# A change to a kernel

A Trainium2 kernel in raw Bass. Each change is traced through the code before it is run; then its result is given, and at the end why.

## The inputs

From the reference program:

~~~python
D_MODEL = 1024
BATCH = 1
SEQ = 256
DEPTH = 2
CHUNK = 64
Q_BLOCK = 128
N_A_LAYERS = DEPTH // 2
N_B_LAYERS = DEPTH - N_A_LAYERS
EPS = 1e-6
NEG = -1e30
A_HEADS = 16
A_HEAD_DIM = D_MODEL // A_HEADS
IDX_HEADS = 8
IDX_DIM = 64
TOPK_MAX = 256
A_IN_COLS = A_HEADS * A_HEAD_DIM + 2 * A_HEAD_DIM + IDX_HEADS * IDX_DIM + IDX_DIM + IDX_HEADS
N_BUCKETS = 32
MAX_DISTANCE = 128
B_HEADS = 16
QK_NOPE = 64
QK_ROPE = 32
QK_DIM = QK_NOPE + QK_ROPE
V_DIM = 64
KV_LORA = 256
Q_LORA = 384
ROPE_THETA = 10000.0
D_FF = 4 * D_MODEL
DEPTH_2 = 1
MLSTM_HEADS = 4
MLSTM_HEAD_DIM = D_MODEL // MLSTM_HEADS
MLSTM_WIDTH = MLSTM_HEADS * MLSTM_HEAD_DIM
MLSTM_CONV = 4
MLSTM_CHUNK = 128
ATTN_GROUPS = ((128, 1), (512, 4), (2048, 16))
ATTN_HEADS_PER_GROUP = 8
ATTN_HEAD_DIM = 64
ATTN_N_GROUPS = len(ATTN_GROUPS)
ATTN_HEADS = ATTN_N_GROUPS * ATTN_HEADS_PER_GROUP
ATTN_WIDTH = ATTN_HEADS * ATTN_HEAD_DIM
ATTN_OUT = ATTN_HEADS_PER_GROUP * ATTN_HEAD_DIM
ATTN_BLOCK = 128
def setup_inputs(seed=0):
    out = dict(first_inputs(seed))
    for name, value in second_inputs(seed + 1).items():
        if name != "x":
            out[name + "_2"] = value
    return out
def setup_inputs(seed=0):
    import zlib
    import numpy as np
    out = dict(_drawn_inputs(seed))
    spreads = {}
    factors = {'a_q_norm': 8.0,
     'a_k_norm': 8.0,
     'kv_norm': 8.0,
     'kv_lora_norm': 8.0,
     'k_norm': 8.0,
     'b_attn_norm': 8.0,
     'b_q_lora_norm': 8.0,
     'b_q_norm': 8.0,
     'norm_mix_g_2': 8.0,
     'conv_b_2': 200.0,
     'mlstm_norm_g_2': 47.006,
     'norm_ffn_g_2': 6.544,
     'rel_bias_2': 2.9,
     'norm_final_g_2': 20.171}
    for name, (base, spread) in spreads.items():
        noise = np.random.default_rng([zlib.crc32(name.encode()), seed]).standard_normal(out[name].shape)
        drawn = base * np.exp(spread * noise) if base else spread * noise
        out[name] = __import__('jax').numpy.asarray(drawn.astype(out[name].dtype))
    for name, factor in factors.items():
        out[name] = (out[name] * factor).astype(out[name].dtype)
    return out
~~~

## The kernel

This version passes the check below. Parts that the changes do not touch are left out, as marked.

~~~python
from contextlib import ExitStack
import math
import numpy as np
import concourse.bass as bass
from concourse import mybir
F32 = mybir.dt.float32
F32R = mybir.dt.float32r
BF16 = mybir.dt.bfloat16
ALU = mybir.AluOpType
ACT = mybir.ActivationFunctionType
AX = mybir.AxisListType.X
P = 128
SEQ = 256
NB = SEQ // P
D = 1024
KT = D // P
CHUNK = 64
EPS = 1e-6
# ... lines 19 to 24 left out
B_HEADS, NOPE, ROPE, V_DIM = 16, 64, 32, 64
QK_DIM = NOPE + ROPE
KV_LORA, Q_LORA = 256, 384
# ... lines 28 to 41 left out
N_RAW, N_SPLIT = 2, 3
SLOT = 2048
# ... lines 44 to 81 left out
def program(nc, t):
    ctx = ExitStack()
    def sb(name, shape, dt=F32):
        return ctx.enter_context(nc.sbuf_tensor(name, shape, dt))
    def sem(name):
        return ctx.enter_context(nc.semaphore(name))
    with ctx:
        sb("fill_front", [P, 96])
        raw = [sb(f"raw{i}", [P, SLOT]) for i in range(N_RAW)]
        whi = [sb(f"whi{i}", [P, SLOT], F32R) for i in range(N_SPLIT)]
        wlo = [sb(f"wlo{i}", [P, SLOT], F32R) for i in range(N_SPLIT)]
        hres = sb("hres", [P, NB, D])
# ... lines 94 to 96 left out
        landing = sb("landing", [P, 2 * SLOT])
# ... lines 98 to 114 left out
        down_raw = sb("down_raw", [P, 3072])
        with nc.sbuf_tensor("arena", [P, 20480], F32) as arena:
# ... lines 117 to 121 left out
        skew_a = nc.dram_tensor("skew_a", (16, P, SEQ), F32, kind="Internal")
        skew_c = nc.dram_tensor("skew_c", (24, P, SEQ), F32, kind="Internal")
        def area(at, *dims, rows=P):
            n = int(np.prod(dims))
            v = arena[0:rows, at:at + n]
            if len(dims) == 2:
                v = v.rearrange("p (a b) -> p a b", b=dims[1])
            if len(dims) == 3:
                v = v.rearrange("p (a b c) -> p a b c", b=dims[1], c=dims[2])
# ... lines 131 to 137 stand in the diff
            for n, e in enumerate(events):
                assert e not in done, e
                done[e] = (s, n + 1)
            return s
        chunks = []
        def add(name, loads, n, lo="pool", down=None):
            chunks.append({"name": name, "loads": loads, "n": n, "lo": lo, "down": down})
            return len(chunks) - 1
        def kview(w):
# ... lines 147 to 158 left out
        for j in range(2):
            for half in range(2):
                add(f"q{j}{'ab'[half]}", [(0, 4, 512, 0, 512, w_in[:, 4 * half:4 * half + 4, A_Q + 512 * j:A_Q + 512 * j + 512])],
                    SLOT, "dve" if j == half == 0 else "pool")
        for j in range(4):
            rows(f"wo{j}", kview(t["a_w_o"][0]), 2 * j, 2, D, lo="dve" if j == 3 else "pool")
# ... lines 165 to 167 left out
        def mlp_chunks(i):
# ... lines 169 to 174 left out
            for x, (kind, j) in enumerate(seq):
# ... lines 176 to 178 left out
                else:
                    rows(f"mlp{i}.d{j}", down[i], 2 * j, 2, D, lo=lo)
# ... lines 181 to 189 left out
        cols("ukv0", wukv, 0, 1024, k=2, lo="dve")
        cols("ukv1", wukv, 1024, 1024, k=2)
        for j in range(1, 4):
            cols(f"uq{j}", wuq, 384 * j, 384, k=3)
        for j in range(4):
            rows(f"bo{j}", kview(t["b_w_o"][0]), 2 * j, 2, D)
        mlp_chunks(1)
        def halves_of(name, j, c0):
            for half in range(2):
                add(f"{name}{j}{'ab'[half]}", [(0, 4, 512, 0, 512, w_in2[:, 4 * half:4 * half + 4, c0 + 512 * j:c0 + 512 * j + 512])],
                    SLOT, "pool" if (name, j) == ("vm", 0) else "dve")
# ... lines 201 to 220 left out
        for j in range(4):
            rows(f"co{j}", kview(t["w_out_2"][0]), 2 * j, 2, D, lo="dve")
# ... lines 223 to 227 left out
            seq += [("g", p + 1), ("u", p + 1), ("d", p)]
        seq.append(("d", NF - 1))
        for x, (kind, j) in enumerate(seq):
            lo = "pool" if x < 2 else "dve"
            if kind == "d":
                rows(f"ffn.d{j}", wd, 2 * j, 2, D, down=(2, j))
            else:
                cols(f"ffn.{kind}{j}", wg if kind == "g" else wu, STEP * j, STEP, lo=lo)
        NC = len(chunks)
# ... lines 237 to 245 stand in the diff
        prev_raw, prev_split = [None] * NC, [None] * NC
        last_raw, last_split = {}, {}
        n_ring, at_split, turn_of = 0, N_SPLIT - 1, None
        for c in range(NC):
            chunk = chunks[c]
# ... lines 251 to 257 stand in the diff
                if name == "ffn.g0":
                    turn_of = at_split + 1
                if name.startswith("ffn."):
                    j = int(name[5:])
                    at_split = (turn_of + ((0 if j == 0 else 2) if name[4] == "g" else (j + 1) % 2)) % N_SPLIT
                else:
                    at_split = (at_split + 1) % N_SPLIT
                split_of[c] = at_split
                prev_split[c] = last_split.get(at_split)
                last_split[at_split] = c
                low_n[chunk["lo"]] += 1
                low[c] = low_n[chunk["lo"]]
            prev_raw[c] = last_raw.get(raw_of[c])
            last_raw[raw_of[c]] = c
            count[raw_of[c]] += 16 * len(chunk["loads"])
            landed[c] = count[raw_of[c]]
        chunk_done = {}
        step_sem = sem("chunk_read")
# ... lines 276 to 280 left out
        full_sem = [sem(f"bank{b}_full") for b in range(8)]
        read_sem = [sem(f"bank{b}_read") for b in range(8)]
# ... lines 283 to 288 left out
        plan("norm_mean_ready", [f"{n}.ms{b}" for n in norms for b in range(2) if n not in ("A", "M0", "B", "M1")])
# ... lines 290 to 293 left out
        HI = sem("activation_high_ready")
# ... lines 295 to 307 left out
        s_const = sem("constants_landed")
        s_ident = sem("identity_landed")
        s_first = sem("first_weights_landed")
        plan("first_weights_high_ready", ["A.first"])
        s_vrow_pool = sem("vectors_landed_by_gpsimd")
        s_ones = sem("vector_rows_cleared")
        s_gain = sem("first_gain_landed")
        s_tab_const = sem("table_constants_landed")
        s_x = [sem(f"x_landed{b}") for b in range(NB)]
        s_tab = sem("tables_stored")
        s_skew = sem("bias_rows_shifted")
        s_toep_a = sem("bias_landed_a")
        s_toep = [sem(f"bias_landed{i}") for i in range(2)]
        s_out = sem("output_stored")
        s_fing = sem("final_gain_landed")
        act_step = sem("act_step")
        dve_step = sem("dve_step")
        pool_step = sem("pool_step")
        plan("constants_cast", ["cast"])
        plan("ones_written", ["ones"])
        plan("a_input_mean_ready", ["A.ms"])
# ... lines 329 to 332 left out
        plan("a_mean_ready", ["A.k.ms", "A.q.ms0", "A.q.ms1"])
# ... lines 334 to 347 left out
        plan("key_latent_summed", ["B.ckd"])
# ... lines 349 to 353 left out
        plan("query_sums_ready", [f"B.q.ms{j}" for j in (0, 3)])
# ... lines 355 to 386 left out
        up_full, half_done = sem("mlp_up_full"), sem("mlp_half_copied")
        sum_done = sem("mlp_halves_summed")
        sq_done, hhi_done, hlo_done = sem("mlp_square_done"), sem("mlp_high_done"), sem("mlp_low_done")
        down_done = sem("mlp_down_done")
        gu_full, silu_done = sem("ffn_gate_up_full"), sem("ffn_silu_done")
        gate_scaled = sem("ffn_gate_scaled")
        down_steps = {2: NF}
        hidden_step = sem("hidden_sums_step")
        hidden_high, hidden_low = sem("hidden_high_ready"), sem("hidden_low_ready")
        down_sum = sem("down_weight_sums_step")
        down_high_raw, down_high_sum = sem("down_weight_high_ready"), sem("down_sum_high_ready")
        down_low_raw, down_low_sum = sem("down_weight_low_ready"), sem("down_sum_low_ready")
        seven_done = sem("down_seven_read")
# ... lines 400 to 408 left out
        A = {"q": area(0, NB, 1024), "sq": area(2048, NB, 1024), "qT": area(4096, KT, SEQ),
             "qiT": area(6144, 4, SEQ), "kiT": area(7168, SEQ), "kvw": area(7424, NB, 200),
             "kid": area(7824, NB, 128), "kdup": area(8080, NB, 128), "kT": area(8336, SEQ),
             "score": area(8592, NB, SEQ), "P": area(9104, 4, 384), "PT": area(10640, 2, 384),
             "o": area(12304, 4, 512), "toep": area(14352, 16, SEQ)}
        vrows = area(14352, 2, P)
        lrow_a, lrow_c = area(14608, 512, rows=16), area(19472, 512, rows=24)
        one_hot_a, one_hot_c = area(15632, 512, rows=32), area(18448, 512, rows=32)
        off_c = area(18960, 512, rows=24)
        casts = area(19984, 2, P)
        relb = area(20240, 64, rows=32)
        half_buf, sum_buf, sqr_buf = area(4096, 2, 512), area(5120, 512), area(5632, 512)
        B = {"k": area(0, NB, 2048), "q": area(4096, NB, 2048), "v": area(8192, NB, 1024),
             "kT": area(10240, 16, SEQ), "qT": area(14336, 16, SEQ), "ckv": area(18432, NB, 288),
             "R": area(19008, NB, 2 * ROPE), "Ra": area(19136, NB, 2 * ROPE), "Rb": area(19264, NB, 2 * ROPE),
             "lsq": area(19392, 288), "zsq": area(10240, 3, SEQ), "ksq": area(16384, 2 * NB, 512), "qsq": area(19680, NB, 384), "lastsq": area(17408, NB, 384),
             "P": area(4096, 4, 384), "PT": area(6144, 2, 384), "o": area(0, 4, 512)}
        C = {"qa": area(0, 12, SEQ), "ka": area(3072, 12, SEQ), "qk": area(6144, 16, SEQ),
             "vm": area(10240, NB * M_HEADS, 257), "so": area(12296, NB, 1024),
             "hm": area(14344, NB, 1024),
             "acc": area(14344, 2, SEQ), "toep": area(16392, 2, GROUPS * SEQ),
             "gT": area(16392, 2, SEQ, rows=M_HEADS), "g": area(16904, 4, SEQ, rows=M_HEADS),
             "E": area(17928, 2, 384), "ST": area(19080, 2, 384),
             "va": area(6144, NB, 1536), "gate": area(10240, 16, SEQ), "P": area(17928, 2, 1152),
             "PT0": area(14344, 2, 768), "PT1": area(9216, 2, 384), "rd": area(15880, SEQ), "y": area(16136, SEQ),
             "junk": area(19464, SEQ),
             "pa": area(0, KT, SEQ), "m": area(2048, 2, 2 * SEQ)}
        neg_row = area(16904 + 2 * SEQ, SEQ + P, rows=M_HEADS)
        ones4 = area(18184, SEQ, rows=M_HEADS)
        down_hi = [down_split[:, 7168 * j:7168 * j + 3584] for j in range(2)]
# ... lines 439 to 445 stand in the diff
        hidden_lo = [xB_flat[:, 2048 * j + 1024:2048 * j + 2048] for j in range(2)]
        gate_buf, rs_row = area(18432, 512), area(18944, SEQ)
        fin_g = area(19456, D)
        fin = area(10240, NB, D)
        seven = {"M1": (4, 1, 0), "M2": (3, 3, 2), "M3": (2, 7, 1), "M4": (1, 2, 6),
                 "M5": (5, 4, 3), "M6": (6, 5, 5), "M7": (7, 6, 4)}
        SEVEN = ("M1", "M6", "M7", "M5", "M2", "M3", "M4")
        ss4, sd, rs, ms = st[:, 314:318], st[:, 2:4], st[:, 4:6], st[:, 0:2]
        spare = st[:, 320:321]
# ... lines 455 to 465 left out
        ckd, ckroot, cks = st[:, 480:484], st[:, 484:488], st[:, 488:490]
        rmean, kbase, qbase, csum = st[:, 490:492], st[:, 492:494], st[:, 494:496], st[:, 310:312]
# ... lines 468 to 479 left out
        const_loads = [(relb[:, 16:40], t["rel_bias_2"]), (one_hot_c, t["c_one_c"]), (off_c, t["c_off_c"]),
                       (casts[:, 0, :], t["c_chunk_mask"]), (casts[:, 1, :], t["c_later"]),
                       (pick_row[:, :], t["c_pick"]), (rope[:, :, :], t["c_rope"]),
                       (ropeg[:, :], t["k_norm"][NOPE:QK_DIM].partition_broadcast(P)), (turn_tab[:, :], t["c_turn"]),
# ... lines 484 to 494 left out
        vrow_loads += [(vrows[V_BK:V_BK + 1, 0, 0:NOPE], t["k_norm"][0:NOPE].unsqueeze(0)),
                       (vrows[V_BQ:V_BQ + 1, 0, 0:QK_DIM], t["b_q_norm"]),
                       (vrows[V_BQ:V_BQ + 1, 0, QK_DIM:P], t["b_q_norm"][:, NOPE:QK_DIM]),
# ... lines 498 to 504 left out
        def _(pe):
# ... lines 506 to 555 left out
            def down_products(c, xh, xl, start, stop, closing, skip=False, banks=(0, 1, 2, 3), quarters=(0, 1, 2, 3)):
                hi, lo = slot(c, 2, D)
# ... lines 558 to 566 left out
            def open_residual(tag):
                for b in range(4):
                    open_bank(f"{tag}.res{b}", res_banks.get(tag, (0, 1, 2, 3))[b])
            def residual_step(tag, j, x, ready, quarters=(0, 1, 2, 3)):
# ... lines 571 to 574 left out
                ins = down_products(c, lambda k, blk: x[:, 0, 2 * j + k, blk * P:blk * P + P],
                                    lambda k, blk: x[:, 1, 2 * j + k, blk * P:blk * P + P],
                                    j == 0, j == 3, names if j == 3 else None,
                                    banks=res_banks.get(tag, (0, 1, 2, 3)), quarters=quarters)
# ... lines 579 to 651 left out
            def seven_products(s, p, order, loop=None, start=False, closing=None, part=None):
                def count(at):
                    return along([at(x) for x in loop[0]], loop[1]) if loop else at(p)
                if part in (None, 0):
                    pe.wait_ge(down_low_raw, count(lambda x: whole_count(s, x)))
                    pe.wait_ge(down_low_sum, count(lambda x: sums_count(s, x)))
                    pe.wait_ge(hidden_low, count(lambda x: whole_count(s, x)))
# ... lines 659 to 667 left out
            def four_products(s, n):
# ... lines 669 to 671 left out
                wh, wl = [w[p % 2][:, 0:2 * D].rearrange("p (k n) -> p k n", n=D) for w in (down_hi, down_lo)]
# ... lines 673 to 972 left out
            def queries_b(j, banks, between=None):
                c = index[f"uq{j}"]
                hi, lo = slot(c, 3, 384)
                weights(c)
                for blk, b in enumerate(banks):
                    out = open_bank(f"uq{j}.{blk}", b)
                    for k in range(3):
                        ins = three(out[:, 0:384], cqT[:, 0, k, blk * P:blk * P + P], cqT[:, 1, k, blk * P:blk * P + P],
                                    hi[:, k, :], lo[:, k, :], k == 0, k == 2)
                    close_bank(ins, f"uq{j}.{blk}")
                    if between and blk == 0:
                        between()
                chunk_done[c] = full[f"uq{j}.1"]
# ... lines 986 to 1006 left out
            def keys_turned(us, banks):
                pe.wait_ge(*read[f"ukv{us[0] // 4}.3"])
                pe.wait_ge(*done[f"B.kr{us[0] // 4}"])
                for u, b in zip(us, banks):
                    heads_turned("k", u, b)
            def queries_turned(us, banks):
                for u, b in zip(us, banks):
                    wait_read(f"uq{u // 2}.1")
                    heads_turned("q", u, b)
            for nt in range(3):
                pe.wait_ge(*done[f"B.z{nt}.lo"])
            queries_b(0, (4, 5), latent_turned)
            for nt in range(3):
                wait_read(f"B.z{nt}")
            out = open_bank("B.zz", 2)
            for blk in range(NB):
                for nt in range(3):
                    ins = nc.tensor.matmul(out[:, blk:blk + 1], B["zsq"][:, nt, blk * P:blk * P + P], ones_sq[:, 0:1],
                                           start=nt == 0, stop=nt == 2)
            close_bank(ins, "B.zz")
            for k in range(2):
                wait_read(f"B.cT{k}")
            keys_values(0, (3, 6, 7, 2))
# ... lines 1030 to 1038 stand in the diff
            queries_turned((2, 3), (3, 6))
            queries_turned((4, 5), (0, 1))
            def logits_b(h):
                if h % 2 == 0:
                    wait_read(f"B.qT{h // 2}")
                    wait_read(f"B.kT{h // 2}")
                out = open_bank(f"B.h{h}.S", logit_bank[h % 4])
                for blk, c0, w in ((0, 0, 128), (1, 128, 256)):
                    nc.tensor.matmul(out[:, c0:c0 + w], B["qT"][:, h, blk * P:blk * P + P],
                                     B["kT"][:, h, 0:w], start=True, stop=False, skip_group_check=True)
# ... lines 1049 to 1051 left out
            def between_b(i):
                if i == 1:
                    queries_turned((6, 7), (6, 7))
# ... lines 1055 to 1272 left out
            def ffn_turn(p, loop=None, closing=None, cut_at=3):
                def count(at):
                    return along([at(x) for x in loop[0]], loop[1]) if loop else at(p)
                wide_step(f"g{p + 1}", 0, count(lambda x: low[index[f"ffn.g{x + 1}"]]), (hidden_step, count(free_up)))
                seven_products(2, p, SEVEN[:cut_at], loop, False, closing, 0)
                wide_step(f"u{p + 1}", 0, count(lambda x: low[index[f"ffn.u{x + 1}"]]),
                          (gate_scaled, count(lambda x: x + 2)))
# ... lines 1280 to 1289 left out
        def _(sp):
            for b in range(NB):
                sp.dma_start(hres[:, b, :], t["x"][0, b * P:b * P + P, :]).then_inc(s_x[b], 16)
            def load(c):
                for off, k, n, col, w, src in chunks[c]["loads"]:
                    dst = raw_bufs[raw_of[c]][:, off:off + k * n].rearrange("p (k n) -> p k n", n=n)
                    sp.dma_start(dst[:, :, col:col + w], src).then_inc(raw_sem[raw_of[c]], 16)
# ... lines 1297 to 1304 left out
            def static(c):
                if c in started:
                    return
                started.add(c)
                if chunks[c]["down"] == (2, 0):
                    sp.wait_ge(*full["pb1.1"])
                if chunks[c]["down"] == (2, 1):
                    sp.wait_ge(*done["C.m3.lo"])
                if prev_raw[c] is not None:
                    freed([c])
                load(c)
            def ring(cs, view, row0, is_down, r):
# ... lines 1317 to 1320 left out
                dst = raw_bufs[raw_of[c]]
                if is_down:
                    src = view[:, bass.ds(r * (2 * dj) + 2 * j0, 2), :]
                    dst = dst.rearrange("p (k n) -> p k n", n=D)
# ... lines 1325 to 1327 left out
                sp.dma_start(dst, src).then_inc(raw_sem[raw_of[c]], 16)
# ... lines 1329 to 1331 left out
            static(0)
            for dst, src in tab_loads:
                sp.dma_start(dst, src).then_inc(s_tab_const, 16)
            static(1)
            c = 2
            while c < NC:
                name = chunks[c]["name"]
                if name in ("mlp0.u0", "mlp1.u0"):
                    i = int(name[3])
                    for x in range(c, c + 7):
                        static(x)
# ... lines 1343 to 1348 left out
                    static(c + 31)
                    c += 32
                elif name == "ffn.g0":
                    static(index["ffn.d0"])
                    for x in range(3):
                        for kind in ("gu", "gud", "gu")[x]:
                            static(index[f"ffn.{kind}{x}"])
                    with sp.Fori(0, 4) as r:
                        for q in range(2):
                            for kind, view, first in (("d", wd, 2), ("g", wg, 3), ("u", wu, 3)):
                                js = [first + 2 * y + q for y in range(4)]
                                ring([index[f"ffn.{kind}{j}"] for j in js], view, js, kind == "d", r)
# ... lines 1361 to 1366 stand in the diff
                    c += 1
                    if name == "q1b":
                        for dst, src in const_loads:
                            sp.dma_start(dst, src).then_inc(s_const, 16)
            sp.wait_ge(*full["co.res3"])
            sp.dma_start(fin_g, t["norm_final_g_2"].partition_broadcast(P)).then_inc(s_fing, 16)
            for b, half in ((0, 0), (0, 1), (1, 0)):
                sp.wait_ge(*done[f"Z.out{b}{half}"])
                sp.dma_start(t["out"][0, b * P:b * P + P, 512 * half:512 * half + 512],
# ... lines 1376 to 1378 left out
        def _(pool):
# ... lines 1380 to 1383 left out
            def run(ins, then=None):
                if then is None:
                    n_pool[0] += 1
                    then = (pool_step, n_pool[0])
                ins.then_inc(then[0], 1)
                pool.wait_ge(*then)
# ... lines 1390 to 1414 left out
            def square_queries(j):
                for blk in range(NB):
# ... lines 1417 to 1419 left out
                    q = B["q"][:, blk, 512 * j:512 * j + 512].rearrange("p (h d) -> p h d", d=P)[:, :, 0:QK_DIM]
                    run(T(B["qsq"][:, blk, :].rearrange("p (h d) -> p h d", d=QK_DIM), q, q, ALU.mult), done[f"B.qsq{j}{blk}"])
# ... lines 1422 to 1427 left out
            for c in range(NC):
# ... lines 1429 to 1432 left out
                if chunks[c]["name"] == "ukv1":
                    rotate_key()
                if chunks[c]["name"] == "uq1":
# ... lines 1436 to 1447 left out
                for at in range(0, n, step):
                    ins = T(wlo[split_of[c]][:, at:at + step], raw_bufs[raw_of[c]][:, at:at + step],
# ... lines 1450 to 1457 left out
        def _(act):
            n_act = [0]
            def run(out, in_, func, then=None, **kw):
                ins = nc.scalar.activation(out, in_, func, **kw)
                if then is None:
                    n_act[0] += 1
                    then = (act_step, n_act[0])
                ins.then_inc(then[0], 1)
                act.wait_ge(*then)
            next_split = [0]
            def split_one(c, landed_value, done_pair):
                act.wait_ge(raw_sem[raw_of[c]], landed_value)
# ... lines 1470 to 1472 left out
                nc.scalar.activation(whi[split_of[c]][:, 0:n], raw_bufs[raw_of[c]][:, 0:n], ACT.Copy).then_inc(hi_sem, 1)
            def split_static(c):
                split_one(c, landed[c], None if prev_split[c] is None else chunk_done[prev_split[c]])
            def down_high(s, p, loop=None, parts=("raw", "sum")):
                def count(at):
                    return along([at(x) for x in loop[0]], loop[1]) if loop else at(p)
                c = down_chunk(s, p)
                if p == down_steps[s] - 1:
                    act.wait_ge(raw_sem[raw_of[c]], landed[c])
                    act.wait_ge(seven_done, sums_count(s, p - 2))
                    nc.scalar.activation(down_hi[p % 2][:, 0:SLOT], raw_bufs[raw_of[c]], ACT.Copy).then_inc(down_high_raw, 1)
                    return
                if "raw" in parts:
                    act.wait_ge(raw_sem[raw_of[c]], count(lambda x: landed[down_chunk(s, x)]))
                    if p >= 2:
                        act.wait_ge(seven_done, count(lambda x: sums_count(s, x - 2)))
                    nc.scalar.activation(down_hi[p % 2][:, 0:1536], raw_bufs[raw_of[c]][:, 512:SLOT],
                                         ACT.Copy).then_inc(down_high_raw, 1)
                if "sum" in parts:
                    act.wait_ge(down_sum, count(lambda x: 3 * sums_count(s, x)))
                    nc.scalar.activation(down_hi[p % 2][:, 1536:3584], wsum.rearrange("p a n -> p (a n)"),
                                         ACT.Copy).then_inc(down_high_sum, 1)
            def hidden_copy(s, p, loop=None):
                def count(at):
                    return along([at(x) for x in loop[0]], loop[1]) if loop else at(p)
                last = p == down_steps[s] - 1
                act.wait_ge(hidden_step, count(lambda x: hidden_count(s, x, 1 if last else 4)))
                if p >= 2:
                    act.wait_ge(seven_done, count(lambda x: sums_count(s, x - 2)))
# ... lines 1502 to 1506 left out
            def split_to(name_or_index):
                last = index[name_or_index] if isinstance(name_or_index, str) else name_or_index
                while next_split[0] <= min(last, NC - 1):
                    c = next_split[0]
                    if not chunks[c]["down"]:
                        split_static(c)
                    next_split[0] += 1
            def ahead(name):
                split_to(index[name] + 2)
# ... lines 1516 to 1525 left out
            def final_norm():
                run(spare, ident[:, 0:1], ACT.Sqrt)
                for b in range(NB):
# ... lines 1529 to 1532 left out
                    act.wait_ge(*done[f"Z.ms{b}"])
                    run(sd[:, b:b + 1], ss4[:, 2 * b:2 * b + 1], ACT.Sqrt, done[f"Z.sd{b}"],
                        bias=ms[:, b:b + 1], scale=1.0 / D)
                act.wait_ge(*done["Z.rs1"])
                run(fin[:, 1, 512:D], fin[:, 1, 512:D], ACT.Copy, done["Z.out11"], scale=rs[:, 1:2])
                act.dma_start(t["out"][0, P:SEQ, 512:D], fin[:, 1, 512:D]).then_inc(s_out, 16)
            def late_norm(n, tag, behind_high=None):
# ... lines 1540 to 1547 left out
                if behind_high is not None:
                    split_to(behind_high)
# ... lines 1550 to 1556 left out
            def mlp(i):
                n = f"M{i}"
                c0, b0 = first_of[f"mlp{i}"], i * NM
                split_to(c0 + 1)
# ... lines 1561 to 1571 left out
                def static(p):
                    a = c0 + 1 + 2 * p
                    step(b0 + p + 1, b0 + p + 1, p % 2, p % 3,
                         [(c, landed[c], chunk_done[prev_split[c]]) for c in (a + 1, a + 2)] if p < NM - 1 else None)
                for p in range(3):
                    static(p)
                with act.Fori(0, 2) as r:
                    for q in range(6):
                        ps_ = [3 + 6 * y + q for y in range(2)]
                        splits = []
                        for w in (1, 2):
                            cs = [c0 + 1 + 2 * p + w for p in ps_]
                            assert len({chunk_done[prev_split[c]][0] for c in cs}) == 1
                            splits.append((cs[0], along([landed[c] for c in cs], r),
# ... lines 1586 to 1589 left out
                static(NM - 1)
# ... lines 1591 to 1610 left out
            act.wait_ge(raw_sem[0], landed[0])
            nc.scalar.activation(whi[0][:, 800:1600], raw[0][:, 800:1600], ACT.Copy).then_inc(hi_sem, 1)
            next_split[0] = 1
            split_to("qi0")
# ... lines 1615 to 1620 left out
            act.wait_ge(*done["A.ms"])
            run(sd, ms, ACT.Sqrt, done["A.sd"])
            split_to("q0a")
            act.wait_ge(s_tab, 16)
            shift_rows(tab_a, skew_a, 16)
            act.wait_ge(*done["A.k.ms"])
# ... lines 1627 to 1638 left out
            split_to("q0b")
# ... lines 1640 to 1644 left out
            split_to("q1a")
            act.wait_ge(s_skew, 16)
            act.dma_start(A["toep"], skew_a.ap().rearrange("h p s -> p h s")).then_inc(s_toep_a, 16)
            split_to("q1b")
# ... lines 1649 to 1656 left out
            def query_root(j):
                act.wait_ge(*done[f"A.q.ms{j}"])
# ... lines 1659 to 1668 left out
            split_to("wo0")
# ... lines 1670 to 1677 left out
            def heads(L, tag, between, behind=0):
                split_at = {"A": {6: 1, 10: 2}, "B": {2: 0, 5: 1, 9: 2}}[L]
                for h in range(16):
                    between(h)
                    if h in split_at:
                        split_to(f"{tag}{split_at[h]}")
# ... lines 1684 to 1697 left out
                split_to(f"{tag}3")
# ... lines 1699 to 1711 left out
            split_to("dqb")
            run(spare, ident[:, 0:1], ACT.Sqrt)
            split_to("dkva")
            for g, (x, v) in enumerate(((xB, V_B), (xA, V_KV))):
                for k in range(KT):
# ... lines 1717 to 1725 left out
                    if g and k == 3:
                        split_to("dkvb")
# ... lines 1728 to 1735 left out
            def input_square(b):
                for i in (2 * b, 2 * b + 1):
                    run(b_junk, hres[:, b, (i % 2) * 512:(i % 2) * 512 + 512],
                        ACT.Square, done[f"B.ss{b}"] if i % 2 else None, accum_out=ss4[:, i:i + 1])
            def copy_queries(j, blk):
                act.wait_ge(*full[f"uq{j}.{blk}"])
                src = psum[:, bank[f"uq{j}.{blk}"], 0:384].rearrange("p (h d) -> p h d", d=QK_DIM)
                q = B["q"][:, blk, 512 * j:512 * j + 512].rearrange("p (h d) -> p h d", d=P)
                if j == 3:
                    run(B["lastsq"][:, blk, :], psum[:, bank[f"uq{j}.{blk}"], 0:384], ACT.Square, done[f"B.qsq3{blk}"])
                run(q[:, :, 0:QK_DIM], src, ACT.Copy)
                run(q[:, :, QK_DIM:P], src[:, :, NOPE:QK_DIM], ACT.Copy, read[f"uq{j}.{blk}"])
# ... lines 1748 to 1755 left out
            def key_root(g):
                act.wait_ge(*done[f"B.k.ms{g}"])
                v = khd[:, 16 * g:16 * g + 16]
                run(v, v, ACT.Sqrt, done[f"B.k.sd{g}"])
            def query_root_b(j):
                act.wait_ge(*done[f"B.q.ms{j}"])
                v = hd.rearrange("p (a h) -> p a h", h=16)[:, :, 4 * j:4 * j + 4]
                run(v, v, ACT.Sqrt, done[f"B.q.sd{j}"])
            def keys_turned(u):
                act.wait_ge(*full[f"B.kT{u}"])
                run(B["kT"][:, 2 * u:2 * u + 2, :], bank_view(f"B.kT{u}", B["kT"][:, 0:2, :]), ACT.Copy, read[f"B.kT{u}"],
                    scale=vec(V_BK))
            for nt in range(3):
                latent_high(nt)
# ... lines 1770 to 1781 stand in the diff
            split_to("ukv1")
            act.wait_ge(*done["B.ckd"])
            run(ckroot, ckd, ACT.Sqrt, done["B.ckroot"])
            copy_queries(0, 0)
            copy_queries(0, 1)
            split_to("uq1")
            act.wait_ge(*done["B.cks"])
            for i in range(4):
                keys_values(0, i)
            key_root(0)
            keys_values(1, 0)
# ... lines 1793 to 1807 stand in the diff
                keys_turned(u)
            act.wait_ge(*done["B.q.ms3"])
            v = hd.rearrange("p (a h) -> p a h", h=16)[:, :, 4:16]
            run(v, v, ACT.Sqrt, done["B.q.sd3"])
            keys_turned(7)
            run(spare, ident[:, 0:1], ACT.Exp)
            heads("B", "bo", lambda h: None, 2)
            mlp(1)
            split_to(index["vm0a"] + 1)
            run(spare, ident[:, 0:1], ACT.Sqrt)
            late_norm("C", "M1")
            for b in range(NB):
                act.wait_ge(*done[f"C.ms{b}"])
                run(sd[:, b:b + 1], ms[:, b:b + 1], ACT.Sqrt, done[f"C.sd{b}"])
            split_to("vm1a")
# ... lines 1823 to 1838 left out
            split_to("qm1")
            for c in range(8):
                at = index["qm0"] + 2 * c
                split_to(at + 3)
# ... lines 1843 to 1846 left out
                if c < 7:
                    split_to(at + 4)
# ... lines 1849 to 1859 left out
            split_to("qa0")
# ... lines 1861 to 1923 left out
            for i in range(4):
                at = index["g0"] + 2 * i
                split_to(at + 2)
# ... lines 1927 to 1935 left out
                split_to(at + 3)
            merge_gate(2)
            merge_gate(3)
            split_to("pa2")
            out_high_c(3)
            split_to("pb1")
# ... lines 1942 to 1946 left out
            split_to("co3")
            c0 = first_of["ffn"]
            down_high(2, 0, None, ("raw",))
            split_to(c0)
            down_high(2, 0, None, ("sum",))
            split_to(c0 + 1)
            late_norm("F", "co", c0 + 2)
            for b in range(NB):
                act.wait_ge(*done[f"F.ms{b}"])
                run(sd[:, b:b + 1], ms[:, b:b + 1], ACT.Sqrt, done[f"F.sd{b}"])
            split_to(c0 + 3)
            act.wait_ge(*full["F.rs"])
            run(rs_row, psum[:, bank["F.rs"], 0:SEQ], ACT.Copy, read["F.rs"])
            def count(at, p, loop):
# ... lines 1961 to 1963 left out
            def gate_silu(p, loop=None):
                act.wait_ge(gate_scaled, count(lambda x: x + 1, p, loop))
                nc.scalar.activation(gate_buf, gate_buf, ACT.Silu).then_inc(silu_done, 1)
            def split_loop(cs, r):
                pairs = [chunk_done[prev_split[c]] for c in cs]
                split_one(cs[0], along([landed[c] for c in cs], r), (pairs[0][0], along([v for _, v in pairs], r)))
# ... lines 1970 to 1996 left out
        def _(dve):
            n_dve = [0]
            V = nc.vector
            def run(ins, then=None):
                if then is None:
                    n_dve[0] += 1
                    then = (dve_step, n_dve[0])
                ins.then_inc(then[0], 1)
                dve.wait_ge(*then)
            def bk(name, c0, c1, rows_=P):
                return psum[0:rows_, bank[name], c0:c1]
            def low_part(c, hi_value=None):
                dve.wait_ge(hi_sem, high[c] if hi_value is None else hi_value)
                n = chunks[c]["n"]
                V.tensor_tensor(wlo[split_of[c]][:, 0:n], raw_bufs[raw_of[c]][:, 0:n], f(whi[split_of[c]][:, 0:n]),
                                ALU.subtract).then_inc(lo_sem["dve"], 1)
            def low_of(name):
                low_part(index[name])
# ... lines 2015 to 2025 left out
            def weight_sums(s, p, loop=None):
# ... lines 2027 to 2031 left out
                at = [landed[down_chunk(s, x)] for x in (loop[0] if loop else (p,))]
                dve.wait_ge(raw_sem[raw_of[c]], along(at, loop[1]) if loop else at[0])
                b = raw_bufs[raw_of[c]].rearrange("p (a n) -> p a n", n=512)
# ... lines 2035 to 2042 left out
            def raw_low(s, p, loop=None):
                at = [whole_count(s, x) for x in (loop[0] if loop else (p,))]
                dve.wait_ge(down_high_raw, along(at, loop[1]) if loop else at[0])
                a, n = (0, SLOT) if p == down_steps[s] - 1 else (512, 1536)
                V.tensor_tensor(down_lo[p % 2][:, 0:n], raw_bufs[N_RAW + p % 2][:, a:a + n], f(down_hi[p % 2][:, 0:n]),
# ... lines 2048 to 2081 left out
            def mean_square(n, b):
                dve.wait_ge(*done[f"{n}.ss{b}"])
                run(V.tensor_tensor(ms[:, b:b + 1], ss4[:, 2 * b:2 * b + 1], ss4[:, 2 * b + 1:2 * b + 2], ALU.add))
                run(V.tensor_scalar(ms[:, b:b + 1], ms[:, b:b + 1], 1.0 / D, EPS, ALU.mult, ALU.add),
                    done[f"{n}.ms{b}"] if n in ("C", "F") else None)
            def late_norm(n, tag, behind_low=None):
# ... lines 2088 to 2104 left out
                for b in range(NB):
                    if n != "F":
                        mean_square(n, b)
                    if n in ("C", "F"):
                        dve.wait_ge(*done[f"{n}.sd{b}"])
                        run(V.reciprocal(late_scale[:, b:b + 1], sd[:, b:b + 1]))
                        run(V.tensor_scalar(scales[:, b, :], ident[:, :], late_scale[:, b:b + 1], None, ALU.mult),
                            done[f"{n}.dg{b}"])
                    else:
                        run(V.reciprocal(late_scale[:, b:b + 1], ms[:, b:b + 1]))
            def final_norm():
                def mean(b):
                    dve.wait_ge(*done[f"Z.ss{b}"])
                    run(V.tensor_scalar(ms[:, b:b + 1], ss4[:, 2 * b + 1:2 * b + 2], 1.0 / D, EPS, ALU.mult, ALU.add),
                        done[f"Z.ms{b}"])
                def factor(b):
                    dve.wait_ge(*done[f"Z.sd{b}"])
                    run(V.reciprocal(rs[:, b:b + 1], sd[:, b:b + 1]), done["Z.rs1"] if b else None)
# ... lines 2123 to 2134 left out
                run(V.tensor_tensor(fin[:, 1, 512:D], hres[:, 1, 512:D], fin_g[:, 512:D], ALU.mult))
# ... lines 2136 to 2142 left out
            def mlp(i, before_it):
# ... lines 2144 to 2161 left out
                def static(p):
                    a = c0 + 1 + 2 * p
                    step(b0 + p + 1, b0 + p + 1, b0 + p if b0 + p else None, p % 2, p % 3, [(c, high[c]) for c in (a + 1, a + 2)] if p < NM - 1 else None)
                for p in range(3):
                    static(p)
# ... lines 2167 to 2172 left out
                static(NM - 1)
# ... lines 2174 to 2182 left out
            low_of("kvwi")
            low_of("qi0")
# ... lines 2185 to 2188 left out
            run(V.tensor_tensor(ms, ss4[:, 0::2], ss4[:, 1::2], ALU.add))
            run(V.tensor_scalar(ms, ms, 1.0 / D, EPS, ALU.mult, ALU.add), done["A.ms"])
            dve.wait_ge(*done["A.sd"])
            run(V.reciprocal(rs, sd), done["A.rs"])
            low_of("qi1")
# ... lines 2194 to 2206 left out
            run(V.tensor_scalar(hd[:, 0:2], hs[:, 0:2], 1.0 / A_DIM, EPS, ALU.mult, ALU.add), done["A.k.ms"])
            low_of("q0a")
            dve.wait_ge(*done["A.k.sd"])
            run(V.reciprocal(hr[:, 0:2], hd[:, 0:2]))
# ... lines 2211 to 2233 left out
            def query_mean(j):
                run(V.tensor_scalar(halves(hd, j), halves(hs, j), 1.0, A_DIM * EPS, ALU.mult, ALU.add), done[f"A.q.ms{j}"])
            def query_factor(j):
                dve.wait_ge(*done[f"A.q.sd{j}"])
                run(V.reciprocal(halves(hr, j), halves(hd, j)), done[f"A.q.rs{j}"])
# ... lines 2239 to 2255 left out
            def normed_out(L, g):
                S = A if L == "A" else B
                dve.wait_ge(*full[f"{L}.o{g}"])
                run(V.reciprocal(rden[:, g * 8:g * 8 + 8], den[:, g * 8:g * 8 + 8]))
# ... lines 2260 to 2267 left out
            def heads(L, row_min, between):
# ... lines 2269 to 2282 left out
                if L == "A":
                    low_of("wo3")
# ... lines 2285 to 2312 left out
            low_of("dqa")
# ... lines 2314 to 2319 left out
                    V.scalar_tensor_tensor(x[:, 1, k, :], psum[:, late_bank["B"][b], at:at + 256], vec(v + k),
                                           f(x[:, 0, k, :]), ALU.mult, ALU.subtract).then_inc(
                        (done[f"B.{'qk'[g]}lo{k}"] if g == 0 or k % 4 < 2 else read[f"B.xT{b}"])[0], 1)
            ckvT = xC[:, 0:1024].rearrange("p (s k n) -> p s k n", s=2, k=2)
            cqT = xC[:, 1024:2560].rearrange("p (s k n) -> p s k n", s=2, k=3)
            def latent_low(nt):
                dve.wait_ge(*done[f"B.z{nt}.hi"])
                run(V.scalar_tensor_tensor(cqT[:, 1, nt, :], bk(f"B.z{nt}", 0, SEQ), vec(V_LQ + nt), f(cqT[:, 0, nt, :]),
                                           ALU.mult, ALU.subtract), done[f"B.z{nt}.lo"])
            def input_mean(b):
                dve.wait_ge(*done[f"B.ss{b}"])
                run(V.tensor_tensor(ms[:, b:b + 1], ss4[:, 2 * b:2 * b + 1], ss4[:, 2 * b + 1:2 * b + 2], ALU.add))
# ... lines 2332 to 2343 stand in the diff
                    src = bk(f"B.dkv{blk}", c0, c1)
# ... lines 2345 to 2357 stand in the diff
            run(V.tensor_scalar(kbase, kbase, QK_DIM * EPS, None, ALU.add))
            run(V.tensor_tensor(kbase, kbase, ckd[:, 0:2], ALU.mult))
            dve.wait_ge(*full["B.zz"])
            run(V.scalar_tensor_tensor(qbase, bk("B.zz", 0, 2), EPS * QK_DIM / Q_LORA, qbase, ALU.mult, ALU.add), read["B.zz"])
            def query_sums(j):
                for blk in range(NB):
                    dve.wait_ge(*done[f"B.qsq{j}{blk}"])
                    c = blk * 16 + 4 * j
                    run(V.tensor_reduce(hs[:, c:c + 4], B["lastsq" if j == 3 else "qsq"][:, blk, :].rearrange("p (h d) -> p h d", d=QK_DIM),
                                        AX, ALU.add), done[f"B.qsum{j}{blk}"])
            def query_means(j, n=1):
                for blk in range(NB):
                    c = blk * 16 + 4 * j
                    run(V.tensor_scalar(hd[:, c:c + 4 * n], hs[:, c:c + 4 * n], qbase[:, blk:blk + 1], None, ALU.add),
                        done[f"B.q.ms{j + n - 1}"] if blk else None)
            def query_factor_b(j, n=1):
                dve.wait_ge(*done[f"B.q.sd{j + n - 1}"])
                a, b = [v.rearrange("p (a h) -> p a h", h=16)[:, :, 4 * j:4 * j + 4 * n] for v in (hr, hd)]
                run(V.reciprocal(a, b))
            def key_sums(g):
                for blk in range(NB):
# ... lines 2379 to 2382 left out
                    run(V.tensor_scalar(khd[:, c:c + 8], khs[:, c:c + 8], kbase[:, blk:blk + 1], 1.0 / QK_DIM,
                                        ALU.add, ALU.mult), done[f"B.k.ms{g}"] if blk else None)
            def key_scale(g):
                dve.wait_ge(*done[f"B.k.sd{g}"])
                v = slice(16 * g, 16 * g + 16)
                run(V.reciprocal(khr[:, v], khd[:, v]))
# ... lines 2389 to 2398 left out
            def queries_turned(u):
                dve.wait_ge(*full[f"B.qT{u}"])
                run(V.tensor_tensor(B["qT"][:, 2 * u:2 * u + 2, :], bk(f"B.qT{u}", 0, 512).rearrange("p (a b) -> p a b", b=SEQ),
                                    turn_tab[:, :].unsqueeze(1).to_broadcast([P, 2, SEQ]), ALU.mult), read[f"B.qT{u}"])
# ... lines 2403 to 2409 left out
            def between_b(h):
                if h == 0:
                    queries_turned(5)
                if h == 1:
                    queries_turned(6)
                    queries_turned(7)
# ... lines 2416 to 2422 left out
            queries_turned(0)
            queries_turned(1)
# ... lines 2425 to 2428 left out
            queries_turned(2)
            queries_turned(3)
# ... lines 2431 to 2433 left out
            queries_turned(4)
# ... lines 2435 to 2510 left out
            def mlstm(h):
# ... lines 2512 to 2516 left out
                for blk in range(NB):
# ... lines 2518 to 2522 left out
                    run(V.reciprocal(mrec[:, c:c + 1], mden[:, c:c + 1]), done[f"C.rec{h}"] if blk else None)
# ... lines 2524 to 2528 left out
            run(V.tensor_scalar(mrstd, mvar, 1.0 / 256, EPS, ALU.mult, ALU.add), done["C.hms"])
            low_to(index["ka3"])
            dve.wait_ge(*done["C.hsd"])
            run(V.reciprocal(mvar, mrstd))
# ... lines 2533 to 2583 left out
            def out_normed(i):
                dve.wait_ge(*full[f"C.y{i}"])
                run(V.reciprocal(C["rd"], bk(f"C.y{i}", SEQ, 512)))
# ... lines 2587 to 2642 left out
            def count(at, p, loop):
# ... lines 2644 to 2646 left out
            def gate_scale(p, loop=None):
                dve.wait_ge(gu_full, count(lambda x: 2 * x + 1, p, loop))
# ... lines 2649 to 2651 left out
            def product(p, loop=None):
                dve.wait_ge(gu_full, count(lambda x: 2 * x + 2, p, loop))
                dve.wait_ge(silu_done, count(lambda x: x + 1, p, loop))
                if p:
                    dve.wait_ge(hidden_low, count(lambda x: whole_count(2, x - 1), p, loop))
                V.tensor_tensor(hidden[:, 0:512], psum[:, (6, 7)[p] if p < 2 else 0, :], gate_buf,
                                ALU.mult).then_inc(hidden_step, 1)
                dve.wait_ge(hidden_step, count(lambda x: hidden_count(2, x, 1), p, loop))
# ... lines 2660 to 2703 left out
def kernel(**inputs):
# ... lines 2705 to 2713 left out
    tensors["out"] = nc.dram_tensor("out_0", (1, SEQ, D), F32, kind="ExternalOutput").ap()
# ... lines 2715 to 2717 left out
~~~

## The check

Each version is built for the chip and then run in the instruction-level simulator with its race detector on. The run must end, and the outputs must be finite and agree with the reference within bounds. A version can fail by a data race, a semaphore race, a deadlock, NaN or inf, wrong values, a read of memory that it has not written, or a refusal by the build. The simulator fills memory that was never written with NaN and refuses most reads of bytes that still belong to an earlier tile. The race detector takes semaphore waits and drains, with what follows from them, as order. Queue order serves between TensorE's matmuls and transposes, except in the row-tile case below; on another engine it does not order a compute instruction's write after an earlier compute instruction's read, whatever the distance. It also counts as data races, when nothing orders them, two engines on one PSUM bank and 32-partition quadrant, reads included; two matmuls from different row tiles of one tiling mode into one bank and quadrant; and two Pool instructions in which different Q7 cores both read or both write the same 16 partitions, the cores being counted from each operand's start partition. A wait on an engine's compute instruction covers its earlier compute instructions. Most reads of SBUF or PSUM bytes last written under another tensor's name are refused, padding included.

## Change 1, to the kernel above

~~~diff
--- before.py
+++ after.py
@@ -131,7 +131,7 @@
             return v
         junk = area(2048, NB, D)
         late_junk = area(18944, 512)
-        b_junk = area(18432, 512)
+        b_junk = area(8192, 512)
         done = {}
         def plan(name, events):
             s = sem(name)
@@ -237,9 +237,11 @@
         index = {c["name"]: n for n, c in enumerate(chunks)}
         raw_sem = [sem(f"weights_landed{i}") for i in range(N_RAW)] + [sem(f"down_weights_landed{i}") for i in range(2)]
         raw_sem += [sem(f"first_weights_landed{i}") for i in range(3)]
+        raw_sem += [sem(f"latent_weights_landed{i}") for i in range(3)]
         hi_sem = sem("weight_high_ready")
         lo_sem = {"pool": sem("weight_low_ready_pool"), "dve": sem("weight_low_ready_dve")}
-        landed, count = [0] * NC, [0] * (N_RAW + 5)
+        landed, count = [0] * NC, [0] * (N_RAW + 8)
+        latent_raws = {"ukv0": 7, "ukv1": 8, "uq1": 9}
         first_raws = (0, 1, 4, 5, 6, 0, 1, 4, 5, 6, 4)
         low, low_n = [0] * NC, {"pool": 0, "dve": 0}
         high, raw_of, split_of = [0] * NC, [0] * NC, [None] * NC
@@ -251,7 +253,7 @@
             if chunk["down"]:
                 raw_of[c] = N_RAW + chunk["down"][1] % 2
             else:
-                raw_of[c] = first_raws[c] if c < len(first_raws) else n_ring % N_RAW
+                raw_of[c] = first_raws[c] if c < len(first_raws) else latent_raws.get(chunk["name"], n_ring % N_RAW)
                 n_ring += 1
                 high[c] = n_ring
                 name = chunk["name"]
@@ -439,7 +441,8 @@
         down_lo = [down_split[:, 7168 * j + 3584:7168 * j + 7168] for j in range(2)]
         wsum = area(14336, 4, 512)
         raw_bufs = [raw[0][:, :], raw[1][:, :], down_raw[:, 0:SLOT], area(16384, SLOT),
-                    landing[:, 0:SLOT], landing[:, SLOT:2 * SLOT], down_raw[:, 0:SLOT]]
+                    landing[:, 0:SLOT], landing[:, SLOT:2 * SLOT], down_raw[:, 0:SLOT],
+                    area(11008, SLOT), area(13056, SLOT), area(15104, 1152)]
         hidden = down_raw[:, SLOT:SLOT + 1024]
         xB_flat = xB[:, :, :, :].rearrange("p s k n -> p (s k n)")
         hidden_hi = [xB_flat[:, 2048 * j:2048 * j + 1024] for j in range(2)]
@@ -1030,9 +1033,9 @@
             keys_values(1, (0, 1, 4, 5))
             queries_b(1, (3, 6))
             keys_turned((0, 1), (7, 2))
+            queries_b(2, (3, 6))
             keys_turned((2, 3), (0, 1))
-            queries_b(2, (4, 5))
-            queries_turned((0, 1), (3, 6))
+            queries_turned((0, 1), (4, 5))
             queries_b(3, (7, 2))
             keys_turned((4, 5), (0, 1))
             keys_turned((6, 7), (4, 5))
@@ -1361,6 +1364,9 @@
                     static(NC - 1)
                     c = NC
                 else:
+                    if name == "dqa":
+                        for x in latent_raws:
+                            static(index[x])
                     static(c)
                     if name == "co3":
                         static(index["ffn.d0"])
@@ -1770,12 +1776,12 @@
             split_to("uq0")
             for nt in range(3):
                 latent_square(nt)
-            for b in range(NB):
-                input_square(b)
+            split_to("ukv0")
+            input_square(0)
             for blk in range(NB):
                 act.wait_ge(*full[f"B.dkv{blk}"])
                 run(B["ckv"][:, blk, :], psum[:, bank[f"B.dkv{blk}"], 0:288], ACT.Copy, done[f"B.ckv{blk}"])
-            split_to("ukv0")
+            input_square(1)
             for k in range(2):
                 act.wait_ge(*full[f"B.cT{k}"])
                 run(ckvT[:, 0, k, :], psum[:, bank[f"B.cT{k}"], 0:SEQ], ACT.Copy, done[f"B.cT{k}.hi"], scale=vec(V_LKV + k))
@@ -1793,15 +1799,17 @@
             split_to("uq2")
             for i in range(1, 4):
                 keys_values(1, i)
+            copy_queries(1, 0)
             key_root(1)
             split_to("uq3")
-            copy_queries(1, 0)
             copy_queries(1, 1)
-            for u in range(4):
-                keys_turned(u)
-            query_root_b(0)
+            keys_turned(0)
+            keys_turned(1)
             copy_queries(2, 0)
             copy_queries(2, 1)
+            keys_turned(2)
+            keys_turned(3)
+            query_root_b(0)
             copy_queries(3, 0)
             copy_queries(3, 1)
             for u in range(4, 7):
@@ -2332,12 +2340,7 @@
             low_of("dkvb")
             for nt in range(3):
                 latent_low(nt)
-            for b in range(NB):
-                input_mean(b)
-            run(V.tensor_scalar(ms, ms, 1.0 / D, EPS, ALU.mult, ALU.add))
-            run(V.reciprocal(rmean, ms))
-            run(V.tensor_scalar(qbase, ms, EPS * QK_DIM * EPS, None, ALU.mult))
-            run(V.tensor_scalar(ckd[:, 0:2], ms, EPS, None, ALU.mult))
+            low_of("ukv0")
             for blk in range(NB):
                 dve.wait_ge(*done[f"B.ckv{blk}"])
                 for c0, c1, sums in ((0, KV_LORA, csum), (KV_LORA, 288, krs)):
@@ -2345,13 +2348,18 @@
                     run(V.tensor_tensor_reduce(out=B["lsq"][:, c0:c1], in0=src, in1=B["ckv"][:, blk, c0:c1], scale=1.0, scalar=0.0, op0=ALU.mult,
                                                op1=ALU.add, accum_out=sums[:, blk:blk + 1]),
                         read[f"B.dkv{blk}"] if c0 else None)
-            run(V.scalar_tensor_tensor(ckd[:, 0:2], csum, 1.0 / KV_LORA, ckd[:, 0:2], ALU.mult, ALU.add))
-            run(V.tensor_tensor(ckd[:, 2:4], ckd[:, 0:2], rmean, ALU.mult), done["B.ckd"])
-            low_of("ukv0")
             for k in range(2):
                 dve.wait_ge(*done[f"B.cT{k}.hi"])
                 run(V.scalar_tensor_tensor(ckvT[:, 1, k, :], bk(f"B.cT{k}", 0, SEQ), vec(V_LKV + k), f(ckvT[:, 0, k, :]),
                                            ALU.mult, ALU.subtract), read[f"B.cT{k}"])
+            for b in range(NB):
+                input_mean(b)
+            run(V.tensor_scalar(ms, ms, 1.0 / D, EPS, ALU.mult, ALU.add))
+            run(V.reciprocal(rmean, ms))
+            run(V.tensor_scalar(qbase, ms, EPS * QK_DIM * EPS, None, ALU.mult))
+            run(V.tensor_scalar(ckd[:, 0:2], ms, EPS, None, ALU.mult))
+            run(V.scalar_tensor_tensor(ckd[:, 0:2], csum, 1.0 / KV_LORA, ckd[:, 0:2], ALU.mult, ALU.add))
+            run(V.tensor_tensor(ckd[:, 2:4], ckd[:, 0:2], rmean, ALU.mult), done["B.ckd"])
             dve.wait_ge(*done["B.ckroot"])
             run(V.reciprocal(cks, ckroot[:, 0:2]), done["B.cks"])
             run(V.tensor_tensor(kbase, krs, rmean, ALU.mult))
~~~

### Trace

1. The diff, hunk by hunk.
   - `b_junk` moves from arena 18432..18944 to 8192..8704.
   - Three semaphores are added as `raw_sem[7..9]`, `count` grows to ten entries, and `latent_raws` is new.
   - `raw_of` becomes 7, 8, 9 for ukv0, ukv1, uq1.
   - `raw_bufs` gains 11008..13056, 13056..15104 and 15104..16256.
   - PE: `queries_b(2)` moves ahead of `keys_turned((2,3))` on banks 3,6, and `queries_turned((0,1))` goes to banks 4,5.
   - SP: the three latent chunks are loaded at "dqa".
   - ACT: the ukv0 split comes earlier, input_square(1) comes after the ckv copies, and the copies and key turns are reordered.
   - DVE: `low_of("ukv0")` comes earlier and the mean/ckd chain comes after the cT lows.

2. Indices and sizes. `raw_sem` holds 2+2+3+3 = 10 entries and `count` holds N_RAW + 8 = 10. `raw_bufs` had entries 0..6, so the new ones are 7, 8, 9. ukv0 and ukv1 are 2 x 1024 = 2048 columns, and uq1 is 3 x 384 = 1152, exactly the third area. All three are F32 SBUF, legal for DMA, ACT, DVE and Pool. No SBUF is allocated. Three semaphores are added against the 256 on the core, of which some are reserved. The total cannot be formed from the printed lines.

3. Ring parity. `n_ring += 1` still runs for latent chunks, so the later alternation of raw 0/1 and every `high` stay as they were. With uq0 at ring r, uq2 is r+4 and its previous raw is uq0. uq3 at r+5 has dkvb as its previous raw. `landed` for raw 0/1 loses a constant offset in mlp1 and later, so the steps that `along` needs stay linear. `low` counters follow chunk order and do not change.

4. Are the new DMAs ordered after older users of 11008..16256? `prev_raw` is None for them, so `static` issues no `freed`. Layer A used "PT" to 11408, "o" 12304..14352 and "toep" from 14352. SP reaches dqa only after the mlp0 branch, whose ring loads and `static(c + 31)` wait for splits of earlier mlp0 chunks. ACT makes those splits after the A heads, with waits on PE's `chunk_done`. That carries the order from A to SP, since a wait on an engine's compute instruction covers its earlier compute instructions. The printed mlp buffers are 4096..6144, and `wsum` at 14336 belongs to the ffn (`down_steps = {2: NF}`). The mlp0 step bodies are left out.

5. Does anything write these areas between landing and split? "zsq" is 10240..11008 and ends exactly at the first buffer. "ksq" starts at 16384, above 16256. "v" ends at 10240, "ckv" starts at 18432, and "q" ends at 8192. None of these meets the new buffers.

6. Who overwrites the raw data afterwards?
   - kT pair 1 is 10752..11264 and touches ukv0's raw. ACT writes it after full B.kT1. PE reached that after keys_values(0), whose weights need ukv0's high and low parts. The DVE read and ACT's own read are therefore before the write by semaphores.
   - kT pairs 5..7 reach ukv1's raw from 13056. They follow keys_values(1).
   - qT pairs 0 and 1 (14336..15360) touch ukv1 and uq1. PE now issues them after queries_b(1), so `weights(uq1)` has waited for Pool's subtraction.
   - qT pairs 2 and 3 (15360..16384) come later still.
   
   Each reuse has a chain.

7. `b_junk` at 8192 lies in B["v"]. The writes are `input_square(0)` and `(1)`, each under `run`, which waits its own completion. ACT writes v in keys_values only after these. Any DVE work past `input_mean(1)` waits B.ss1. Layer A's kdup, kT and score in those bytes are long finished. The old place would now overlap live ckv after the reordering, and the new one does not.

8. Do splits stall? Split slots rotate by three: ukv0's previous is dkva, ukv1's is dkvb, uq1's is uq0, uq2's is ukv0 and uq3's is ukv1. The earlier `split_to("ukv0")` needs PE to have finished dkva, which needs no ckv copy. DVE's `low_of("ukv0")` after `latent_low` waits that split; ACT has passed the latent highs by then. No cycle.

9. The ckd chain. ACT makes ss0, ckv0, ckv1, ss1, cT0, cT1, ukv1 split, then waits B.ckd. DVE makes ukv0 low, reduces of dkv (releasing those banks), cT lows, then means and B.ckd. DVE's cT lows need only ACT's cT highs, which come before ACT's B.ckd wait. `csum`, `ms` and `ckd[:,0:2]` are written before their reads, and `kbase` still reads `rmean` after it is made. Could B.ss and B.ckv share one planned semaphore? That would make `run` wait a value not yet reached. The plans that hold them are left out.

10. PE banks by hand.
    - queries_b(1): banks 3 and 6 after reads of ukv0.0 and ukv0.1.
    - keys_turned(0,1): banks 7 and 2 after ukv0.2 and ukv0.3.
    - queries_b(2): banks 3 and 6 after reads of uq1.0 and uq1.1.
    - keys_turned(2,3): banks 0 and 1 after ukv1.0 and ukv1.1.
    - queries_turned(0,1): banks 4 and 5 after ukv1.2 and ukv1.3.
    - queries_b(3): banks 7 and 2 after kT0 and kT1.
    - keys_turned(4,5): banks 0 and 1 after kT2 and kT3.
    - keys_turned(6,7): banks 4 and 5 after qT0 and qT1.
    - queries_turned(2,3): banks 3 and 6 after uq2.

11. ACT against that order: ukv1 reads, copy(1,0), key_root(1), uq3 split (needs keys_values(1) on PE), copy(1,1), kT0, kT1, copy(2,0), copy(2,1), kT2, kT3, root 0, copy(3), kT4... PE's queries_b(2) needs copy(1,1), which is earlier. queries_b(3) needs kT0 and kT1, earlier than copy(3). The orders match. DVE may sit in its query factor for B.q.sd0, now after copy(2). The path to copy(2) runs through Pool's low of uq2. Pool's work before it is left out, and the printed squares read the copies, not the factors.

12. "lastsq" 17408..18176 overlays ksq. copy(3) still follows key_root(1), which waits B.k.ms1 from DVE's sums. Later waits such as read uq1.1 on bank 6 are on counts PE has already passed, so increments by the next occupant do not disturb them.

13. Weighing. No certain fault was found. The riskiest new access is the unguarded DMA into 11008..16256 at dqa; `static(c + 31)` of mlp0, standing before it on SP, closes it. Left over are unseen plan groupings and Pool's order, where a deadlock would be the form of failure. The forecast is that the version passes.

Verdict before the run: it passes the check (chance of passing: 83 in 100).

### Result

The version passed the check. It also gave the right result on a Trainium2 chip.

## Why change 1 passed

A near version failed with a data race:

~~~text
RaceCondition: Single-core race (core 0)
WRITE(arena) without proper synchronization with prior op READ(arena) which is DVE instruction #310, but this WRITE is only synchronized with DVE instructions through #308.
Prior Instruction I-9417 : DVE TENSOR_TENSOR_REDUCE wait:S[key_latent_copied]>=1 out=[dt.float32@arena_set+19392:[[20480, 128], [1, 256]], dt.float32@st_set+310:[[496, 128], [1, 1]]] in=[dt.float32@psum_set+1536:[[4096, 128], [1, 256]], dt.float32@arena_set+18432:[[20480, 128], [1, 256]], 0, 1] isa_opcode=174 verify=True op_name=TENSOR_TENSOR_REDUCE rd1_en=True subdim=0 shape=CustomDveShape.TTSS imm2=0.0 row=2 perf_max=0 stateful=False 
[cut]
~~~

From that version to this one:

~~~diff
--- before.py
+++ after.py
@@ -132,5 +132,5 @@
         junk = area(2048, NB, D)
         late_junk = area(18944, 512)
-        b_junk = area(18432, 512)
+        b_junk = area(8192, 512)
         done = {}
         def plan(name, events):
~~~

The easiest place to break was `input_square(1)`. It now runs after both `B["ckv"]` copies on ACT and writes 512 columns to `b_junk`. `B["ckv"]` holds 18432..19008, so the old `b_junk`, 18432..18944, lies inside it. `b_junk = area(8192, 512)` moves that output to 8192..8704, inside `B["v"]`. ACT itself fills that area later, in `keys_values`, and each `run` waits for its own completion.

The near version differs only in that line and still has 18432. Its message names DVE #310, a TENSOR_TENSOR_REDUCE waiting for `key_latent_copied` >= 1 and reading 256 columns at arena 18432 with its sum at st 310. That is the first block's `in1=B["ckv"][:, blk, c0:c1]` with `csum`. The unsynchronised WRITE(arena) is cut from the message; it is likely the first square of `input_square(1)`. No printed wait puts ACT's write behind that DVE read, and the message says the write is ordered only through #308. The write could also replace the latent before it is summed.

In the kernel before the change, both squares stood ahead of the copies, and DVE waited for the copies, so the old place was safe.

The deciding rule is from the message and the check: a write needs a semaphore path from an earlier read on another engine.

The trace in hindsight. Step 7 decided it: it found that "The old place would now overlap live ckv after the reordering, and the new one does not", which is the near version's fault. Step 13 ranks the latent-weight DMAs as the riskiest access, while the near run broke at the junk output. The doubt in step 9 about B.ss and B.ckv sharing a semaphore is settled by the pass; the message also shows the first latent copy counted as 1 on `key_latent_copied`. Steps 3, 4 and 8 rest partly on left-out chunk orders and mlp bodies, and step 11 on Pool's unseen order; the pass shows no stall or race there.

To carry over. When a scratch write is moved later on one engine, list every buffer sharing its bytes that became live in between, and find the wait that puts other engines' reads of them before the write, or check that the scratch was moved to bytes that are free then.
